# A change to a kernel

A Trainium2 kernel in raw Bass. Each change is traced through the code before it is run; then its result is given, and at the end why.

## The inputs

From the reference program:

~~~python
D_MODEL = 1024
BATCH = 1
SEQ = 512
DEPTH = 1
A_WIDTH = 256
A_GROUPS = 4
A_GDIM = A_WIDTH // A_GROUPS
CHUNK = 128
B_WIDTH = 256
POOL_WINDOWS = (2, 4, 8, 16)
B_GROUPS = len(POOL_WINDOWS)
B_GDIM = B_WIDTH // B_GROUPS
C_HEADS = 4
C_HEAD_DIM = 64
C_VDIM = 2 * C_HEAD_DIM
C_QK_WIDTH = C_HEADS * 2 * C_HEAD_DIM
C_V_WIDTH = C_HEADS * C_VDIM
Q_BLOCK = 128
N_BUCKETS = 32
MAX_EXACT = 16
MAX_DISTANCE = 128
IN_COLS = 2 * A_WIDTH + B_WIDTH + 2 * C_QK_WIDTH + C_V_WIDTH
N_BRANCH = 3
D_FF = 2816
CONV_WIDTH = 3
EPS = 1e-6
MEM_LEN = 256
A_HEADS = 8
A_HEAD_DIM = 64
A_WIDTH_2 = A_HEADS * A_HEAD_DIM
MOBA_BLOCK = 256
MOBA_TOPK = 3
G_HEADS = 4
G_WIDTH = D_MODEL - A_WIDTH_2
G_HEAD_V = G_WIDTH // G_HEADS
G_KEY_WIDTH = G_WIDTH // 2
G_HEAD_K = G_KEY_WIDTH // G_HEADS
G_GATE_RANK = 16
G_GATE_NORM = 16.0
G_CHUNK = 64
MIX_WIDTH = A_WIDTH_2 + G_WIDTH
IN_SPLITS = (A_WIDTH_2, A_WIDTH_2, A_WIDTH_2, G_KEY_WIDTH, G_KEY_WIDTH, G_WIDTH, G_GATE_RANK, G_WIDTH)
X_HEADS = 4
def setup_inputs(seed=0):
    out = dict(first_inputs(seed))
    for name, value in second_inputs(seed + 1).items():
        if name != "x":
            out[name + "_2"] = value
    return out
def setup_inputs(seed=0):
    import zlib
    import numpy as np
    out = dict(_drawn_inputs(seed))
    spreads = {}
    factors = {'b_gate': 8.0,
     'sgu_ln_g': 3.821,
     'sgu_ln_b': 8.0,
     'sgu_b': 2.968,
     'diff_lam': 6.582,
     'conv_b': 8.0,
     'b_gate_2': 2.76,
     'g_norm_2': 3.052,
     'norm_xattn_2': 8.0,
     'norm_mem_2': 7.251,
     'norm_mlp_2': 5.9}
    for name, (base, spread) in spreads.items():
        noise = np.random.default_rng([zlib.crc32(name.encode()), seed]).standard_normal(out[name].shape)
        drawn = base * np.exp(spread * noise) if base else spread * noise
        out[name] = jnp.asarray(drawn.astype(out[name].dtype))
    for name, factor in factors.items():
        out[name] = (out[name] * factor).astype(out[name].dtype)
    return out
~~~

## The kernel

This version passes the check below. Parts that the changes do not touch are left out, as marked.

~~~python
import math
import numpy as np
import concourse.bass as bass
from concourse import mybir
F32 = mybir.dt.float32
F32R = mybir.dt.float32r
U32 = mybir.dt.uint32
ALU = mybir.AluOpType
ACT = mybir.ActivationFunctionType
AX_X = mybir.AxisListType.X
P = 128
D = 1024
KT = D // P
# ... lines 14 to 24 left out
NB = 32
# ... lines 26 to 65 left out
    at = 0
# ... lines 67 to 74 left out
class Panel:
    def __init__(self, first, step=0, i=0):
# ... lines 77 to 80 left out
        self.stage = row % RING
# ... lines 82 to 84 left out
class Counted:
    def __init__(self, sem, before):
        self.sem, self.before = sem, before
    def at(self, n):
        return self.before + n
class Up1:
    def __init__(self, v):
        self.index = P_UP + v
        self.slot = self.index % RING
        self.stage, self.round = self.index % RING, self.index // RING + 1
# ... lines 95 to 98 left out
        self.half = half_of1(c, i)
# ... lines 100 to 108 left out
        self.c, self.j, self.half = c, j, (j // 2) % 2 if j < P6A else j % 2
# ... lines 110 to 129 left out
def weights1(dram, p, r):
    if isinstance(p, Unit1):
        return dram["down1"][p.c, r, :, D * p.half:D * p.half + p.width]
    return dram["up1"][p.number, r]
class Up2:
    def __init__(self, u):
# ... lines 136 to 138 left out
        self.stage, self.round = row % RING, row // RING + 1
class Unit2:
    def __init__(self, c, j):
        self.c, self.j, self.half = c, j, (j // 2) % 2 if j < P6A else j % 2
# ... lines 143 to 147 left out
        self.c, self.half, self.product, self.lap = c, g, product, 2 * c - 1 + g
# ... lines 149 to 155 left out
        self.eng, self.sem, self.n, self.per, self.i = eng, sem, 0, 0, 0
# ... lines 157 to 177 left out
def semaphores(nc):
# ... lines 179 to 181 left out
    (s.panel_done, s.lo_ready, s.hi_ready, s.evac) = named(
        "panel_done lo_ready hi_ready evac")
    (s.steps, s.vec_in, s.consts_in, s.early_in) = named(
        "steps vec_gate_base_in consts_late_base_in early_grow_in")
    (s.line_in, s.lines_out, s.lines_set, s.line_done) = named(
        "line_in lines_out lines_set line_done_x_turned")
    (s.line_copied, s.x_hi, s.x_squared, s.h_ready) = named(
        "line_copied_x_copied x_hi x_squared h_ready")
# ... lines 190 to 250 left out
        "acted2 act2_hi act2_ready final_scaled")
    s.first_in, s.first_hi = named("first_in first_hi")
    (s.mem_scaled, s.silued, s.blank_set) = named(
        "mem_scaled silued blank_set_half_ready_o_rest_og_rest_y_squared")
    s.a_cleared, s.ke_cleared, s.q_scaled, s.qk_product = named("a_cleared ke_cleared q_scaled qk_product")
    (s.xk_hi, s.xk_ready, s.xv_hi, s.xv_ready) = named(
        "xk_hi xk_ready xv_hi xv_ready")
    s.load = named(" ".join(f"load{n}" for n in range(RING)))
# ... lines 259 to 266 stand in the diff
    s.combined1 = Counted(s.va_gelu, 1)
    s.summed1 = Counted(s.v_normed, 1)
    s.taken1 = Counted(s.ln_pow, 1)
# ... lines 270 to 276 stand in the diff
    s.block_copied, s.block_taken = Counted(s.tapped, FT1), Counted(s.conved, FT1)
    s.x_scaled, s.x_combined = Counted(s.gelued, FT1), Counted(s.acted, FT1)
    s.xs_hi, s.xs_ready = Counted(s.act_hi, FT1), Counted(s.act_ready, FT1)
    s.rectified = Counted(s.act_steps, 1)
    s.combined = Counted(s.va_gelu, 1 + FT1 // 2)
    s.summed = Counted(s.v_normed, 1 + sums)
    s.taken = Counted(s.ln_pow, 1 + 6 * CHUNKS1)
    s.seeded = Counted(s.lam_exps, 1 + CHUNKS1)
    s.x_turned = Counted(s.line_done, 1)
# ... lines 286 to 294 stand in the diff
def build(nc, dram, out):
    s = semaphores(nc)
    b = place(nc)
    scratch = nc.dram_tensor("bias_lines", (HEADS, P * LINE), F32).ap()
    line_dram = nc.dram_tensor("bias_line", (HEADS, LINE), F32).ap()
    with nc.Block() as block:
        @block.sync
        def _(sp):
            sync_program(nc, sp, s, b, dram, scratch, out)
        @block.scalar
        def _(act):
            scalar_program(nc, act, s, b, dram, scratch, line_dram, out)
# ... lines 307 to 310 left out
        def _(pool):
            gpsimd_program(nc, pool, s, b, dram)
# ... lines 313 to 316 left out
def place(nc):
    b = Names()
    base = (nc.sbuf_base + 31) // 32 * 32
    def at(name, offset, shape, dt=F32):
        return nc.alloc_sbuf_tensor_at(name, [P] + shape, dt, offset=base + int(offset))
# ... lines 322 to 329 left out
    b.stage = nxt("stage", [RING, D])
    b.wh = nxt("wh", [RING, D], F32R)
    b.wl = nxt("wl", [RING, D], F32R)
# ... lines 333 to 347 left out
    b.pick = nxt("pick", [16], F32R)
# ... lines 349 to 375 left out
    b.onehot = at("onehot", R(96), [T])
    b.tables = at("tables", R(98), [HEADS])
# ... lines 378 to 474 left out
    b.expo = sm[:, 8:24]
# ... lines 476 to 518 left out
def xn_block(b, name):
    part, n = {"X21": (0, 0), "X11": (0, 1), "X11T": (0, 1), "X22": (1, 0), "X12": (1, 1),
               "S1": (0, 0), "S3": (0, 1), "S2": (0, 2), "Q3": (1, 2)}[name]
    return b.xn[part][:, n, :, :]
# ... lines 523 to 532 left out
def x_sum_of(b, product):
    part, n = {Q5: (0, 0), P7: (0, 1), P6: (0, 2), Q3: (1, 1)}[product]
    return b.xn[part][:, n, :, :]
# ... lines 536 to 540 left out
def f32(ap):
    return ap.bitcast(F32)
def parts_of(b, p):
    n = p.index if isinstance(p.index, int) else p.first
    if P_XO <= n < P_FF2:
        return b.wh2[:, p.slot, :], b.wl2[:, p.slot, :]
    if P_PROJ + RING <= n < P_UP:
        return b.wh3[:, p.slot, :], b.wl3[p.slot][:]
    return b.wh[:, p.slot, :], b.wl[:, p.slot, :]
def col(b, name, k):
    at = VEC[name]
    return b.vec[:, bass.ds(at + k, 1)] if not isinstance(k, int) else b.vec[:, at + k:at + k + 1]
def sync_program(nc, sp, s, b, dram, scratch, out):
# ... lines 554 to 573 stand in the diff
        sp.wait_ge(s.lo_ready, u + 1)
        sp.dma_start(b.stage[:, u, :], stream[RING + u]).then_inc(s.load[u], 16)
    sp.dma_start(b.early[:], dram["early"]).then_inc(s.early_in, 16)
    sp.dma_start(b.ws[:], dram["sgu_w"]).then_inc(s.early_in, 16)
    sp.dma_start(b.inv[:], dram["inv_count"]).then_inc(s.early_in, 16)
    sp.dma_start(b.poolw[:], dram["pool_w"]).then_inc(s.early_in, 16)
    for u in range(2, RING):
        sp.wait_ge(s.lo_ready, u + 1)
        sp.dma_start(b.stage[:, u, :], stream[RING + u]).then_inc(s.load[u], 16)
    with sp.Fori(2, P_UP // RING) as g:
        for u in range(RING):
            sp.wait_ge(s.lo_ready, RING * g + u - RING + 1)
            sp.dma_start(b.stage[:, u, :], stream[RING * g + u]).then_inc(s.load[u], 16)
    def load_row(row, before):
        sp.wait_ge(s.lo_ready, before + 1)
        sp.dma_start(b.stage[:, row % RING, :], stream[row]).then_inc(s.load[row % RING], 16)
    def base1(p):
        sp.dma_start(b.raw_sum[:, p.half, 0:p.width], weights1(dram, p, 0)).then_inc(s.base_in1[p.half].sem, 16)
    def block1(p, r):
        sp.dma_start(b.raw1[:, r, p.half, 0:p.width], weights1(dram, p, r)).then_inc(s.block_in1[p.half][r].sem, 16)
# ... lines 594 to 605 left out
    for c in range(CHUNKS1):
        for i in range(GROUPS1[c]):
# ... lines 608 to 616 left out
            sp.wait_ge(s.lo_ready, p.index + 1)
            block1(after, 0)
            sp.wait_ge(s.lo_ready, Block1(c, i, Q3).index + 1)
            block1(after, 2)
            sp.wait_ge(s.lo_ready, Block1(c, i, P7).index + 1)
# ... lines 622 to 624 left out
            sp.wait_ge(s.lo_ready, Block1(c, i, R4).index + 1)
            block1(after, 3)
        if c < CHUNKS1 - 1:
            halves = [half_of1(c + 1, i) for i in range(2)]
            for h in halves:
                sp.wait_ge(s.lo_ready, Unit1(c, P1A + 2 * h).index + 1)
# ... lines 631 to 634 left out
            for r, j in ((1, P7A), (2, Q3A), (3, R4A)):
                for h in halves:
                    sp.wait_ge(s.lo_ready, Unit1(c, j + h).index + 1)
                    block1(next_use1(c, h), r)
    sp.wait_ge(s.panel_done, Block1(CHUNKS1 - 1, GROUPS1[-1] - 1, P7).index + 1)
    for u in range(RING):
        sp.dma_start(b.stage[:, (start + u) % RING, :], stream[start + u]).then_inc(s.load[(start + u) % RING], 16)
# ... lines 642 to 644 left out
    with sp.Fori(lap, end // RING) as g:
        for u in range(RING):
            sp.wait_ge(s.lo_ready, RING * g + (u + UNITS1 - RING + 1))
            sp.dma_start(b.stage[:, u, :], stream[RING * g + u]).then_inc(s.load[u], 16)
    for row in range(end // RING * RING, end + RING):
        load_row(row, row + UNITS1 - RING)
    def weights(c, h, unit, r):
        return dram["down2"][c, r, :, h, :] if unit else dram["up2"][Block2(c, h, P1).number, r]
    def base(c, h, unit):
        sp.dma_start(b.raw_sum[:, h, :], weights(c, h, unit, 0)).then_inc(s.base_in[h].sem, 16)
    def block(c, h, unit, r):
        sp.dma_start(b.raw[:, r, h, :], weights(c, h, unit, r)).then_inc(s.block_in[h][r].sem, 16)
    sp.wait_ge(s.panel_done, P_FF2)
    sp.wait_ge(s.lo_ready, Up2(PLAIN2 - 1).index + 1)
# ... lines 659 to 667 left out
    for c in range(CHUNKS2):
        for h in halves2(c):
            sp.wait_ge(s.lo_ready, Block2(c, h, P1).index + 1)
# ... lines 671 to 673 left out
            for r, product in ((1, P7), (2, Q3), (3, R4)):
                sp.wait_ge(s.lo_ready, Block2(c, h, product).index + 1)
                block(c, h, True, r)
        if c < CHUNKS2 - 1:
            for h in range(2):
                sp.wait_ge(s.lo_ready, Unit2(c, P1A + 2 * h).index + 1)
# ... lines 680 to 683 left out
            for r, j in ((1, P7A), (2, Q3A), (3, R4A)):
                for h in range(2):
                    sp.wait_ge(s.lo_ready, Unit2(c, j + h).index + 1)
                    block(c + 1, h, False, r)
    for t, sem, count in ((2, s.final_scaled, 1), (3, s.rows_scaled.sem, s.rows_scaled.at(1)),
                          (0, s.rows_scaled.sem, s.rows_scaled.at(2)), (1, s.final_scaled, 2)):
        sp.wait_ge(sem, count)
        sp.dma_start(out[P * t:P * t + P, :], b.scaled[:, t, :]).then_inc(s.out_done, 16)
    sp.wait_ge(s.out_done, 16 * TT)
def scalar_program(nc, act, s, b, dram, scratch, line_dram, out):
    A = nc.scalar.activation
    def AR(*args, **kw):
# ... lines 696 to 702 stand in the diff
            act.wait_ge(s.panel_done, p.index - RING + 1)
        A(parts_of(b, p)[0], b.stage[:, p.stage, :], ACT.Copy).then_inc(s.hi_ready, 1)
    def x_parts(k, name, evac, sums=None):
        if sums is not None:
            act.wait_ge(s.sums, sums)
        if evac is not None:
            act.wait_ge(s.evac, evac + 1)
        AR(b.hh[:, k, :], b.x[:, k, :], ACT.Copy, scale=col(b, name, k)).then_inc(s.x_hi, 1)
    def x_square(k, half):
        AR(b.tmp[:, half, :], b.x[:, k, :], ACT.Square).then_inc(s.x_squared, 1)
    def row(n):
# ... lines 714 to 740 stand in the diff
    row(1)
    act.wait_ge(s.evac, E_U + 1)
    A(b.u[:, 0, :], b.u[:, 0, :], ACT.Gelu).then_inc(s.u_ready, 1)
    hi(Panel(P_U + 1 + RING))
    act.wait_ge(s.evac, E_U + 2)
    A(b.u[:, 1, :], b.u[:, 1, :], ACT.Gelu).then_inc(s.u_ready, 1)
    hi(Panel(P_VA + RING))
# ... lines 748 to 755 left out
    act.dma_start(line_dram, b.lines[0:HEADS, :]).then_inc(s.lines_out, 16)
# ... lines 757 to 759 left out
    act.wait_ge(s.lines_out, 16)
    act.dma_start(scratch.rearrange("h (p j) -> h p j", p=P),
                  line_dram.unsqueeze(1).to_broadcast([HEADS, P, LINE])).then_inc(s.lines_out, 16)
# ... lines 763 to 767 left out
    act.wait_ge(s.lines_out, 32)
    def gate(g, half, dst, evac):
        act.wait_ge(s.evac, evac + 1)
        bias = b.half_bg[:, g:g + 1] if isinstance(g, int) else b.half_bg[:, bass.ds(g, 1)]
        AR(dst, b.tmp[:, half, :], ACT.Tanh, bias=bias, scale=0.5).then_inc(s.gated, 1)
# ... lines 773 to 777 left out
    with act.Fori(0, 4) as i:
        act.dma_start(b.bias[:], bias_tile(scratch, i)).then_inc(s.bias_in, 16)
        act.wait_ge(s.evac, E_K + 4)
        AR(b.qh[:], b.qk[:, i, :], ACT.Copy, scale=0.125).then_inc(s.qk_hi, 1)
        AR(b.kh[:], b.qk[:, 4 + i, :], ACT.Copy).then_inc(s.qk_hi, 1)
        act.wait_ge(s.evac, E_V + 4)
        AR(b.vh[:], b.v[:, :, bass.ds(P * i, P)], ACT.Copy).then_inc(s.v_hi, 1)
# ... lines 785 to 804 left out
    for pair in range(2):
# ... lines 806 to 808 left out
        for h in (2 * pair, 2 * pair + 1):
            act.wait_ge(s.o_squared, 2 * pair + h + 1)
            AR(b.osqh[:, h, :], b.osq[:, h, :], ACT.Copy).then_inc(s.o_squared, 1)
    for u in range(8):
# ... lines 813 to 821 left out
        if 3 <= u < 7:
            h = u - 3
            act.wait_ge(s.o_normed, h + 1)
            A(b.ych[:, h, :], b.o[:, h, :], ACT.Copy, scale=b.subln).then_inc(s.yc_hi, 1)
    act.wait_ge(s.yab_ready, 4)
    act.wait_ge(s.yc_ready, 4)
    for i in range(2):
        for u in range(4):
            hi(Panel(P_PROJ + u + RING + RING * i))
            act.wait_ge(s.m_summed, 4 * i + u + 1)
            AR(b.mh[:, 4 * i + u, :], b.tmp[:, 0, :], ACT.Copy, scale=0.5).then_inc(s.m_hi, 1)
# ... lines 833 to 849 left out
    def up_hi1(p):
        act.wait_ge(s.load[p.stage], 16 * p.round)
        act.wait_ge(s.panel_done, p.index - RING + 1)
        A(b.wh[:, p.slot, :], b.stage[:, p.stage, :], ACT.Copy).then_inc(s.hi_ready, 1)
    def block_hi1(p):
# ... lines 855 to 861 left out
        else:
            r = {P1: 0, Q3: 2, P2: 3}[p.product]
            act.wait_ge(s.block_in1[h][r].sem, s.block_in1[h][r].at(16 * p.lap + 16))
        act.wait_ge(s.panel_done, p.index - RING + 1)
        A(b.wh[:, p.slot, 0:p.width], weight_block1(b, p), ACT.Copy).then_inc(s.hi_ready, 1)
# ... lines 867 to 878 left out
    def tap1(j, a, waits):
        act.wait_ge(s.evac, waits)
        act.wait_ge(s.acted, j - j % 2)
        AR(b.cb[:, a, :], b.gb[:, a, :], ACT.Identity, bias=col(b, "conv_b", j),
           scale=col(b, "conv2", j)).then_inc(s.tapped, 1)
# ... lines 884 to 907 left out
    def gain_x(k):
        m, j = divmod(k, 2)
        tokens = lambda ap: ap.rearrange("p (h c) -> p h c", h=2)
        AR(b.xn[j][:, 0:2, m, :], tokens(b.x[:, k, :]), ACT.Copy,
           scale=col(b, "ffn_norm_g", k)).then_inc(s.x_gained.sem, 1)
    def xn_hi(name):
        act.wait_ge(s.xn_ready.sem, s.xn_ready.at(XN_READY.index(name) + 1))
        if name in SUM_STAGE:
            last = max(v for v in range(PLAIN1) if Up1(v).stage == SUM_STAGE[name])
            act.wait_ge(s.lo_ready, Up1(last).index + 1)
# ... lines 918 to 1003 left out
    def next_hi(k):
        AR(b.hh[:, k, :], b.x[:, k, :], ACT.Copy, scale=b.gg[:, k:k + 1]).then_inc(s.x_hi, 1)
    def next_squares(n, k):
        if n > 4:
            act.wait_ge(s.sums, 18 + n - 2)
        AR(b.sq1[:, n % 4, :] if n else b.sumsq[:], b.x[:, k, :], ACT.Square).then_inc(s.x_squared, 1)
        if n > 4:
            act.wait_ge(s.sums2, n - 2)
        AR(b.sq2[:, n % 4, :] if n else b.sum2[:], b.x[:, k, :], ACT.Square,
           scale=col(b, "final_norm_g", k)).then_inc(s.x_second, 1)
# ... lines 1014 to 1028 left out
    block2_scalar(nc, act, s, b, dram, scratch, A, AR, hi, row, x_parts, x_square, residual_loop, exp_pair)
# ... lines 1030 to 1035 left out
def vector_program(nc, dve, s, b):
    V = nc.vector
# ... lines 1038 to 1040 left out
    def lo(p):
        dve.wait_ge(s.hi_ready, p.index + 1)
        wh, wl = parts_of(b, p)
        if isinstance(p.index, int) and p.index == P_GLR:
            rest, stage = gate_rest(wh), gate_rest(b.stage[:, p.stage, :])
            V.tensor_tensor(rest, stage, f32(rest), ALU.subtract).then_inc(s.lo_ready, 1)
            return
        V.tensor_tensor(wl, b.stage[:, p.stage, :], f32(wh), ALU.subtract).then_inc(s.lo_ready, 1)
# ... lines 1049 to 1051 left out
    def x_rest(k, name, count):
        dve.wait_ge(s.x_hi, count)
        scale = b.gg[:, bass.ds(k, 1)] if name == "gg" else col(b, name, k)
        V.scalar_tensor_tensor(b.hl[:, k, :], b.x[:, k, :], scale, f32(b.hh[:, k, :]),
# ... lines 1056 to 1059 left out
        V.tensor_tensor(b.sumsq[:], b.sumsq[:], b.tmp[:, half, :], ALU.add).then_inc(s.sums, 1)
    def mean(n, width=D, eps=1e-6):
        dve.wait_ge(s.col_done, n)
        V.tensor_scalar(b.mean, b.ps[:, 7, 0:4], 1.0 / width, eps, ALU.mult, ALU.add).then_inc(s.mean_ready, 1)
    st.mark(V.memset(b.expo, -0.5))
    V.memset(b.rrow[:], 0.0).then_inc(s.blank_set, 1)
    for buf in (b.xb[:, 0, 0:16], b.xb[:, 1, 0:16], b.s1[:, 0:16], b.s2[:, 0:16]):
# ... lines 1067 to 1087 stand in the diff
    V.tensor_scalar(b.mean, b.sums[:, 0:TT], 1e-6, None, ALU.add).then_inc(s.mean_ready, 1)
    st.mark(V.tensor_scalar(b.half_bg[:], b.vec[:, VEC["b_gate"]:VEC["b_gate"] + 24], 0.5, None, ALU.mult))
    st.mark(V.tensor_scalar(b.subln, col(b, "subln", 0), 1.0 - LAM_INIT, None, ALU.mult))
    st.mark(V.tensor_tensor(b.gg[:], b.vec[:, VEC["final_norm_g"]:VEC["final_norm_g"] + 8],
                            b.vec[:, VEC["norm_mix"]:VEC["norm_mix"] + 8], ALU.mult))
    dve.wait_ge(s.consts_in, 16)
    lo(Panel(P_U + RING))
    dve.wait_ge(s.pow_done, 1)
# ... lines 1096 to 1099 left out
    dve.wait_ge(s.early_in, 64)
# ... lines 1101 to 1243 left out
    for h in range(4):
        dve.wait_ge(s.o_squared, 2 * (h // 2) + h + 3)
        V.tensor_tensor(b.osql[:, h, :], b.osq[:, h, :], f32(b.osqh[:, h, :]), ALU.subtract).then_inc(s.o_rest.sem, 1)
# ... lines 1247 to 1316 left out
    def up_lo1(p):
        dve.wait_ge(s.hi_ready, p.index + 1)
        V.tensor_tensor(b.wl[:, p.slot, :], b.stage[:, p.stage, :], f32(b.wh[:, p.slot, :]),
                        ALU.subtract).then_inc(s.lo_ready, 1)
    def block_lo1(p):
        dve.wait_ge(s.hi_ready, p.index + 1)
        V.tensor_tensor(b.wl[:, p.slot, 0:p.width], weight_block1(b, p), f32(b.wh[:, p.slot, 0:p.width]),
                        ALU.subtract).then_inc(s.lo_ready, 1)
    def second_sum1(p):
        h, w = p.half, p.width
        dve.wait_ge(s.block_in1[h][2].sem, s.block_in1[h][2].at(16 * p.lap + 16))
# ... lines 1328 to 1579 left out
def gpsimd_program(nc, pool, s, b, dram):
    G = nc.gpsimd
    G.memset(b.lines[0:HEADS, T:LINE], NEG).then_inc(s.lines_set, 1)
    def power(n):
        pool.wait_ge(s.mean_ready, n)
        G.tensor_tensor(b.rs, b.mean, b.expo[:, 0:4], ALU.pow).then_inc(s.pow_done, 1)
    power(1)
    pool.wait_ge(s.early_in, 64)
# ... lines 1588 to 1590 left out
    G.tensor_tensor(b.ln_rs, b.ln_var, b.expo[:, 0:4], ALU.pow).then_inc(s.ln_pow, 1)
    pool.wait_ge(s.omean_ready, 1)
    G.tensor_tensor(b.ors, b.omean, b.expo, ALU.pow).then_inc(s.opow_done, 1)
    power(2)
    def add_first1(p):
# ... lines 1596 to 1601 left out
        G.dma_start(b.raw_sum[:, h, 0:p.width], weights1(dram, p, 1), accum_op=ALU.add).then_inc(s.added_in1[h], 16)
    def add_third1(p):
        h = p.half
        pool.wait_ge(s.block_in1[h][1].sem, s.block_in1[h][1].at(16 * p.lap + 16))
        if p.number != 1:
            pool.wait_ge(s.added_in1[h], 32 * p.lap + 16)
        G.dma_start(b.raw1[:, 1, h, 0:p.width], weights1(dram, p, 2), accum_op=ALU.add).then_inc(s.added_in1[h], 16)
# ... lines 1609 to 1624 left out
    G.tensor_tensor(b.rsa, b.mean, b.expo[:, 0:4], ALU.pow).then_inc(s.pow_a, 1)
    pool.wait_ge(s.mean_b, 1)
    G.tensor_tensor(b.rs, b.mean, b.expo[:, 0:4], ALU.pow).then_inc(s.pow_done, 1)
    pool.wait_ge(s.mmean_ready, 1)
    G.tensor_tensor(b.mrs, b.mmean, b.expo[:, 0:MT], ALU.pow).then_inc(s.mpow_done, 1)
# ... lines 1630 to 1635 left out
    for n in range(2):
        pool.wait_ge(s.gmean_ready, n + 1)
        G.tensor_tensor(b.grs[:, 8 * n:8 * n + 8], b.gmean[:, 8 * n:8 * n + 8], b.expo[:, 0:8],
                        ALU.pow).then_inc(s.gpow_done, 1)
    power(4)
    def weights(c, h, unit, r):
        return dram["down2"][c, r, :, h, :] if unit else dram["up2"][Block2(c, h, P1).number, r]
# ... lines 1643 to 1650 left out
    def add_third(c, h, unit):
        lap = lap_of(c, h, unit)
        pool.wait_ge(s.block_in[h][1].sem, s.block_in[h][1].at(16 * lap + 16))
# ... lines 1654 to 1663 left out
    for n, part in enumerate((slice(2, 4), slice(0, 1), slice(1, 2))):
        pool.wait_ge(s.mean_ready, 6 + n)
        G.tensor_tensor(b.rs[:, part], b.mean[:, part], b.expo[:, part], ALU.pow).then_inc(s.pow_done, 1)
def tensor_program(nc, pe, s, b):
    MM = nc.tensor.matmul
    def three(out, wh, wl, xh, xl, start, stop):
        MM(out, wh, xh, start=start, stop=False, skip_group_check=True)
        MM(out, wh, xl, start=False, stop=False, skip_group_check=True)
        return MM(out, wl, xh, start=False, stop=stop, skip_group_check=True)
    def begin(p, e):
        pe.wait_ge(s.lo_ready, p.index + 1)
        if e is not None:
            pe.wait_ge(s.evac, e - 3)
    def w(p, a, n=P):
        wh, wl = parts_of(b, p)
        return wh[:, a:a + n], wl[:, a:a + n]
    def features(p, e, slot, xh=None, xl=None, tiles=range(KT), last=KT, width=T, ready=None, between=None):
        xh, xl = (b.hh, b.hl) if xh is None else (xh, xl)
        begin(p, e)
        for n, k in enumerate(tiles):
# ... lines 1684 to 1687 left out
            wh, wl = w(p, P * n)
            ins = three(b.ps[:, slot, 0:width], wh, wl, xh[:, k, 0:width], xl[:, k, 0:width], k == 0, k == last - 1)
        ins.then_inc(s.panel_done, 1)
    def head_sums(out, high, rest, h):
        MM(out, b.pick[:, 4 * h:4 * h + 4], high[:, h, :], start=h == 0, stop=False)
        return MM(out, b.pick[:, 4 * h:4 * h + 4], rest[:, h, :], start=False, stop=h == 3)
# ... lines 1694 to 1708 left out
    def row(n):
        if n == 3:
            pe.wait_ge(s.rs_ready, 1)
        else:
            pe.wait_ge(s.pow_done, n)
        spread(b.ps[:, 7, :], b.rs).then_inc(s.row_done, 1)
    def x_ready(base):
        return lambda k: pe.wait_ge(s.h_ready, base + k + 1)
# ... lines 1717 to 1733 stand in the diff
                if u == 0:
                    pe.wait_ge(s.h_ready, k + 1)
                wh, wl = w(p, P * k)
                ins = three(b.ps[:, u, :], wh, wl, b.hh[:, k, :], b.hl[:, k, :], k == 0, k == KT - 1)
            if k == KT - 1:
                ins.then_inc(s.panel_done, 1)
    for m in range(2):
# ... lines 1741 to 1744 left out
        for k in range(4 * m, 4 * m + 4):
            if k == 6:
                row(1)
            wh, wl = w(p, 256 * (k - 4 * m), 256)
            for t in range(TT):
                tok = slice(P * t, P * t + P)
                ins = three(b.ps[:, 2 + t // 2, 256 * (t % 2):256 * (t % 2) + 256],
                            b.hh[:, k, tok], b.hl[:, k, tok], wh, wl, k == 0 and t % 2 == 0, k == KT - 1)
# ... lines 1753 to 1769 left out
    for g in range(2):
        part = slice(64 * g, 64 * g + 64)
        for f in range(2):
            ins = MM(b.ps[part, 6 + f, :], b.poolw[part, f, :], b.pool[part, f, :], start=True, stop=True)
            if g:
                ins.then_inc(s.poolmm_done, 1)
    def tokens(first, e0, done, between={}):
        for m in range(4):
            p = Panel(first + m)
            begin(p, None)
            for t in range(TT):
# ... lines 1781 to 1784 left out
                for n in range(2):
                    k = 2 * m + n
                    wh, wl = w(p, 512 * n, 512)
                    tok = slice(P * t, P * t + P)
                    ins = three(b.ps[:, (e0 + t) % 4, :], b.hh[:, k, tok], b.hl[:, k, tok], wh, wl,
# ... lines 1790 to 1794 left out
    def score(i, qb):
# ... lines 1796 to 1799 left out
        for n, (q, k) in enumerate(((b.qh, b.kh), (b.qh, b.kl), (b.ql, b.kh))):
            for c in range(2):
                part = slice(64 * c, 64 * c + 64)
                ins = MM(b.ps[:, 4 + 2 * (qb % 2) + c, 0:width], q[part, tok], k[part, 0:width], start=n == 0,
# ... lines 1804 to 1842 left out
    for u in range(8):
# ... lines 1844 to 1849 left out
        if u == 0:
            for h in range(4):
                pe.wait_ge(s.o_rest.sem, s.o_rest.at(h + 1))
# ... lines 1853 to 1856 left out
    for i in range(2):
        for u in range(4):
# ... lines 1859 to 1861 left out
            for r, (xh, xl, ks) in enumerate(((b.yabh, b.yabl, (0, 1)), (b.yabh, b.yabl, (2, 3)),
# ... lines 1863 to 1869 left out
                for k in ks:
                    wh, wl = w(p, P * n)
                    ins = three(b.ps[:, 4 * (u % 2) + r, :], wh, wl, xh[:, k, :], xl[:, k, :], k == ks[0],
# ... lines 1873 to 1875 left out
    def four_chunks(p0, e0, xh, xl, ready, between):
        for half in range(2):
            for u in range(4):
# ... lines 1879 to 1883 left out
                for k in range(4 * half, 4 * half + 4):
# ... lines 1885 to 1888 left out
                    wh, wl = w(p, P * k)
                    ins = three(b.ps[:, (e0 + u) % 4, :], wh, wl, xh[:, k, :], xl[:, k, :], k == 0, k == KT - 1)
# ... lines 1891 to 1897 left out
    def up1(v):
        p = Up1(v)
        pe.wait_ge(s.lo_ready, p.index + 1)
        pe.wait_ge(s.evac, E_UP - 1 + v if v < 2 else E_UP + max(v - 3, 0))
        for k in range(KT):
# ... lines 1903 to 1908 left out
            ins = three(b.ps[:, v % 4, :], b.wh[:, p.slot, P * k:P * k + P], b.wl[:, p.slot, P * k:P * k + P],
                        b.hh[:, k, :], b.hl[:, k, :], k == 0, k == KT - 1)
        ins.then_inc(s.panel_done, 1)
    def block1(c, i, product, opens=False):
        p = Block1(c, i, product)
        pe.wait_ge(s.lo_ready, p.index + 1)
# ... lines 1915 to 1923 left out
        for m in range(PAIRS2):
            for n in range(2):
                at = M * m + P * n
                ins = three(b.ps[:, bank, M * n:M * n + M], b.wh[:, p.slot, at:at + P], b.wl[:, p.slot, at:at + P],
                            high[:, m, :], low[:, m, :], opens and m == 0 and n == 0, m == PAIRS2 - 1)
        ins.then_inc(s.panel_done, 1)
    def unit1(c, j, opens=False):
        p = Unit1(c, j)
        pe.wait_ge(s.lo_ready, p.index + 1)
        for m in p.pairs:
            if j < P6A:
                pe.wait_ge(s.act_ready, FIRST1[c] + 2 * m + 1 + j % 2)
            for n in range(4):
                at = T * (m % 2) + P * n
                ins = three(b.ps[:, PRODUCT_BANK[j] + n // 2, M * (n % 2):M * (n % 2) + M],
                            b.wh[:, p.slot, at:at + P], b.wl[:, p.slot, at:at + P], b.xch[:, m, COMBINATION[j], :],
# ... lines 1940 to 1992 left out
def block2_scalar(nc, act, s, b, dram, scratch, A, AR, hi, row, x_parts, x_square, residual_loop, exp_pair):
    hi(Panel(P_QA + RING))
    act.dma_start(b.mem[:], dram["mem"]).then_inc(s.mem_in, 16)
    hi(Panel(P_QA + 1 + RING))
    act.wait_ge(s.sums2, 9)
    act.dma_start(b.mem_rows[:], dram["mem_rows"]).then_inc(s.mem_rows_in, 16)
# ... lines 1999 to 2003 left out
    for r in range(2):
        act.dma_start(b.wgu[64 * r:64 * r + 64, :], dram["wgu"]).then_inc(s.gate_in.sem, 16)
    act.wait_ge(s.mem_rows_in, 16)
    for t in range(MT):
        A(b.mem_rows[:, t, :], b.mem_rows[:, t, :], ACT.Square, scale=1.0 / 32,
# ... lines 2009 to 2018 left out
    def pair_parts(i):
# ... lines 2020 to 2023 left out
        AR(b.qh[:], b.qk[:, i, :], ACT.Copy, scale=0.125).then_inc(s.qk_hi, 1)
        AR(b.kh[:], b.qk[:, 4 + i, :], ACT.Copy).then_inc(s.qk_hi, 1)
    def pair_body(i, last):
# ... lines 2027 to 2051 left out
        AR(b.tmp[:, 0, :], b.rg[:, i, :], ACT.Tanh, scale=0.5).then_inc(s.gated, 1)
# ... lines 2053 to 2065 left out
    act.dma_start(b.masks[:], dram["late"].rearrange("p (l q) -> p l q", q=P)).then_inc(s.late_in.sem, 16)
# ... lines 2067 to 2071 left out
    A(b.la[:], b.la[:], ACT.Exp, scale=-1.0).then_inc(s.act_steps, 1)
# ... lines 2073 to 2080 left out
    A(b.ebl, run[:, CHUNK - 1::CHUNK], ACT.Exp, scale=1.0 / 16).then_inc(s.last_exped, 1)
    hi(Panel(P_VG + 1 + RING))
    act.wait_ge(s.kd_shift, 1)
    A(b.diag[:], b.diag[:], ACT.Exp, scale=1.0 / 16).then_inc(s.kd_exped, 1)
    hi(Panel(P_VG + 2 + RING))
    act.wait_ge(s.rs_ready, 1)
    for t in range(TT):
# ... lines 2088 to 2091 left out
        A(b.vg[:, t, :], b.ps[:, (E_VG + t) % 4, :], ACT.Copy, scale=b.rs[:, t:t + 1]).then_inc(s.evac, 1)
    A(b.qb[:].rearrange("p r t -> p (r t)"), run, ACT.Exp, scale=1.0 / 16).then_inc(s.b_exped, 1)
# ... lines 2094 to 2096 left out
    def memory_values(m):
        hi(Panel(P_XV + m + RING))
        if m % 4 == 3:
            act.wait_ge(s.mpow_done, 1)
            for t in range(MT):
                A(b.vx[:, t, 512 * (m // 4):512 * (m // 4) + 512], b.ps[:, (E_XV + 2 * (m // 4) + t) % 4, :],
                  ACT.Copy, scale=b.mrs[:, t:t + 1]).then_inc(s.evac, 1)
    for n, size in enumerate(LEVELS):
        act.wait_ge(s.shifted, n + 1)
        _, first, second = level_views(b.ee[:, n % 2, :], size)
        A(second, second, ACT.Exp, scale=1.0 / 16).then_inc(s.level_exped, 1)
        A(first, first, ACT.Exp, scale=-1.0 / 16).then_inc(s.level_exped, 1)
# ... lines 2109 to 2112 left out
    for h in range(4):
# ... lines 2114 to 2116 left out
        AR(b.gsqh[:, h, :], b.gsq[:, h, :], ACT.Copy).then_inc(s.og_squared, 1)
    act.wait_ge(s.gcol_done, 1)
    A(b.gsum[0:4, :], b.ps[0:4, 4, :], ACT.Copy).then_inc(s.og_squared, 1)
    for h in range(4):
        act.wait_ge(s.og_normed, h + 1)
        A(b.yh2[:, 4 + h, :], b.og[:, h, :], ACT.Copy, scale=b.half_gn).then_inc(s.y_hi, 1)
# ... lines 2123 to 2133 left out
    def xq(j):
# ... lines 2135 to 2137 left out
        A(b.qxh[:, j % 2, :], b.tmp[:, j % 2, :], ACT.Copy, scale=XSCALE).then_inc(s.xq_hi, 1)
# ... lines 2139 to 2180 left out
    def block_hi(p):
# ... lines 2182 to 2188 left out
        else:
            r = {P1: 0, Q3: 2, P2: 3}[p.product]
            act.wait_ge(s.block_in[h][r].sem, s.block_in[h][r].at(16 * p.lap + 16))
        act.wait_ge(s.panel_done, p.index - RING + 1)
        A(b.wh[:, p.slot, :], weight_block(b, p), ACT.Copy).then_inc(s.hi_ready, 1)
# ... lines 2194 to 2197 left out
        to = b.mix[:, 2 * (u % 2):2 * (u % 2) + 2, :]
# ... lines 2199 to 2216 left out
    def scale_x(k):
        m, j = divmod(k, 2)
        tokens = lambda ap: ap.rearrange("p (h c) -> p h c", h=2)
        AR(b.xn[j][:, 0:2, m, :], tokens(b.x[:, k, :]), ACT.Copy,
           scale=col(b, "norm_mlp", k)).then_inc(s.x_scaled.sem, 1)
    def x_sums_hi(product):
        act.wait_ge(s.x_combined.sem, s.x_combined.at(X_SUMS.index(product) + 1))
        act.wait_ge(s.lo_ready, Up2(PLAIN2 - 1).index + 1)
# ... lines 2225 to 2291 left out
    for c in range(CHUNKS2):
# ... lines 2293 to 2332 left out
        if c == CHUNKS2 - 1:
            act.dma_start(b.grow[:], dram["grow"]).then_inc(s.grow_in.sem, 16)
# ... lines 2335 to 2339 left out
    def y_square(n, t, part, to):
        at = 2 * (n % 4)
        if n >= 4:
            act.wait_ge(s.y_squared.sem, s.y_squared.at(n - 3))
        A(b.mix[:, at:at + 2, :], b.y[:, t, part].rearrange("p (h c) -> p h c", c=M), ACT.Square, scale=1.0 / 32,
          accum_out=b.sums[:, to:to + 1]).then_inc(s.y_squared.sem, 1)
    def row_scale(t):
        A(b.scaled[:, t, :], b.scaled[:, t, :], ACT.Copy, scale=b.rs[:, t:t + 1]).then_inc(s.rows_scaled.sem, 1)
# ... lines 2348 to 2366 left out
def block2_vector(nc, dve, s, b, st, lo, evac_row, mean, x_rest, x_sum, residual_loop, score_pair):
    V = nc.vector
# ... lines 2369 to 2420 left out
    def pair_body(i, last):
# ... lines 2422 to 2435 left out
        def out(c):
            dve.wait_ge(s.pv_done, 2 * i + 4 + c + 1)
            part = slice(64 * c, 64 * c + 64)
            V.tensor_copy(b.oa[part, i, :], b.ps[part, 7 if c else 4, :]).then_inc(s.o_evac, 1)
# ... lines 2440 to 2611 left out
    for h in range(4):
# ... lines 2613 to 2615 left out
        V.tensor_tensor(b.gsql[:, h, :], b.gsq[:, h, :], f32(b.gsqh[:, h, :]), ALU.subtract).then_inc(s.og_rest.sem, 1)
# ... lines 2617 to 2648 left out
        for half in range(2):
# ... lines 2650 to 2702 left out
    def block_lo(p):
        dve.wait_ge(s.hi_ready, p.index + 1)
        V.tensor_tensor(b.wl[:, p.slot, :], weight_block(b, p), f32(b.wh[:, p.slot, :]),
                        ALU.subtract).then_inc(s.lo_ready, 1)
    def second_sum(p):
        h = p.half
        dve.wait_ge(s.block_in[h][2].sem, s.block_in[h][2].at(16 * p.lap + 16))
# ... lines 2710 to 2887 left out
    def row_mean(t):
        dve.wait_ge(s.y_squared.sem, s.y_squared.at(7 + t))
# ... lines 2890 to 2903 left out
    dve.wait_ge(s.y_squared.sem, s.y_squared.at(6))
# ... lines 2905 to 2912 left out
def block2_tensor(nc, pe, s, b, MM, three, begin, w, features, head_sums, turn_heads, column_sums, row, spread, x_ready, tokens, score, turn,
# ... lines 2914 to 2928 left out
    for half in (LATER, SOONER):
        for u in range(2):
# ... lines 2931 to 2933 left out
            for k in half:
                if u == 0:
                    pe.wait_ge(s.h_ready, 16 + (k - 4 if half is LATER else k + 4) + 1)
                wh, wl = w(p, P * k)
# ... lines 2938 to 2989 left out
    def logits():
# ... lines 2991 to 2994 left out
        for r in range(2):
            part = slice(64 * r, 64 * r + 64)
# ... lines 2997 to 3002 left out
    for h in range(4):
        part = slice(64 * (h % 2), 64 * (h % 2) + 64)
        MM(b.ps[:, 4 + h, :], b.ones[part, :], b.tmp[part, h // 2, :], start=True, stop=True).then_inc(s.level_done, 1)
    def xv(m):
        p = Panel(P_XV + m)
        begin(p, None)
        half = m // 4
        for t in range(MT):
# ... lines 3011 to 3013 left out
            for n in range(2):
                k = 2 * (m % 4) + n
                wh, wl = w(p, 512 * n, 512)
# ... lines 3017 to 3035 left out
    for level in range(1, len(LEVELS) + 1):
# ... lines 3037 to 3041 left out
        if LEVELS[level - 1] == 1:
            for r in range(2):
                for a in range(2):
                    part = slice(64 * a, 64 * a + 64)
# ... lines 3046 to 3050 left out
        for c in range(2 * TT):
            for a in range(2):
                part = slice(64 * a, 64 * a + 64)
# ... lines 3054 to 3060 left out
    def from_states(r):
        for c in range(1, NC):
            tok = slice(CHUNK * c, CHUNK * c + CHUNK)
            for a in range(2):
                part = slice(64 * a, 64 * a + 64)
# ... lines 3066 to 3073 left out
    def gated_sums():
        pe.wait_ge(s.og_evac, 1)
        for h in range(4):
            pe.wait_ge(s.og_rest.sem, s.og_rest.at(h + 1))
# ... lines 3078 to 3090 left out
    def mix(u, ks, first, last):
# ... lines 3092 to 3094 left out
        for k in ks:
            if u == 0 or k < 4:
                pe.wait_ge(s.y_ready, k + 1)
            wh, wl = w(p, P * k)
# ... lines 3099 to 3174 left out
    def up(u, turned=None):
        p = Up2(u)
        pe.wait_ge(s.lo_ready, p.index + 1)
# ... lines 3178 to 3198 left out
    def block(c, g, product, opens=False):
        p = Block2(c, g, product)
        pe.wait_ge(s.lo_ready, p.index + 1)
# ... lines 3202 to 3211 left out
    def part(p, m, t, first, last):
# ... lines 3213 to 3217 left out
    def unit(c, j, opens=False):
        p = Unit2(c, j)
        pe.wait_ge(s.lo_ready, p.index + 1)
        if (c or p.half) and p.product in (P1, Q5, P7):
# ... lines 3222 to 3281 left out
    pe.wait_ge(s.lo_ready, Unit2(CHUNKS2 - 1, R4B).index + 1)
# ... lines 3283 to 3294 left out
def quarters1(w):
    w = w.reshape(-1, 2, P, 2, T).transpose(1, 3, 2, 0, 4)
    out = np.zeros((CHUNKS1, 4, P, 2 * D), w.dtype)
    for c, (first, n) in enumerate(zip(FIRST1, TILES1)):
        part = w[:, :, :, first // 2:(first + n) // 2].reshape(2, 2, P, -1)
        for r, (j, half) in enumerate(((0, 0), (0, 1), (1, 1), (1, 0))):
# ... lines 3301 to 3316 left out
def shape_constants():
# ... lines 3318 to 3324 left out
    onehot = (bucket[None] == np.arange(NB)[:, None]).astype(np.float32)
# ... lines 3326 to 3332 left out
def layout(a):
# ... lines 3334 to 3336 left out
    stream = [chunk_panels(w_in[:, 0:256]), row_panels(w_in[:, 256:512]), chunk_panels(w_in[:, 512:768]),
# ... lines 3338 to 3355 left out
    consts, inv, onehot = shape_constants()
# ... lines 3357 to 3359 left out
    tables = np.concatenate([a["rel_bias"], a["rp_table_2"]], 1)
# ... lines 3361 to 3379 left out
def kernel(**inputs):
# ... lines 3381 to 3384 left out
    dram = {k[:-5]: nc.dram_tensor(k, v.shape, mybir.dt.from_np(v.dtype), kind="ExternalInput").ap()
# ... lines 3386 to 3390 left out
~~~

## The check

Each version is built for the chip and then run in the instruction-level simulator with its race detector on. The run must end, and the outputs must be finite and agree with the reference within bounds. A version can fail by a data race, a semaphore race, a deadlock, NaN or inf, wrong values, a read of memory that it has not written, or a refusal by the build. The simulator fills memory that was never written with NaN and refuses most reads of bytes that still belong to an earlier tile.

## Change 1, to the kernel above

~~~diff
--- before.py
+++ after.py
@@ -259,8 +259,8 @@
     s.x_in = named(" ".join(f"x_raw_in{n}" for n in range(4)))
     uses = [uses_of1(h) for h in range(2)]
     sums = 2 * sum(GROUPS1) + 4 * CHUNKS1
-    s.block_in1 = ([Counted(sem, 32) for sem in s.x_in],
-                   [Counted(s.line_in, 32), Counted(s.lines_out, 32), Counted(s.first_in, 16), Counted(s.early_in, 64)])
+    s.block_in1 = ([Counted(sem, 48) for sem in s.x_in],
+                   [Counted(s.line_in, 32), Counted(s.lines_out, 32), Counted(s.first_in, 32), Counted(s.early_in, 64)])
     s.base_in1 = Counted(s.consts_in, 16), Counted(s.vec_in, 16)
     s.block_copied1, s.xn_ready = Counted(s.m_summed, KT), Counted(s.yab_written, 4)
     s.x_gained, s.xn_hi, s.xn_lo = Counted(s.m_hi, KT), Counted(s.m_hi, 2 * KT), Counted(s.m_ready, KT)
@@ -270,7 +270,7 @@
     s.seeded1 = Counted(s.lam_exps, 1)
     s.gate_in, s.late_in = Counted(s.vec_in, 16 + 16 * uses[1]), Counted(s.consts_in, 16 + 16 * uses[0])
     s.base_in = Counted(s.consts_in, 32 + 16 * uses[0]), Counted(s.vec_in, 48 + 16 * uses[1])
-    s.block_in = ([Counted(sem, 32 + 16 * uses[0]) for sem in s.x_in],
+    s.block_in = ([Counted(sem, 48 + 16 * uses[0]) for sem in s.x_in],
                   [Counted(sem, 16 * len(range(n, P_FF2 - UNITS1 + PLAIN2, RING))) for n, sem in enumerate(s.load)])
     s.added_in1 = named("added_in0 added_in1")
     s.added_in = [Counted(sem, 32 * n) for sem, n in zip(s.added_in1, uses)]
@@ -286,9 +286,9 @@
     s.x_copied = Counted(s.line_copied, 1)
     s.grow_in = Counted(s.early_in, 64 + 16 * uses[1])
     s.half_ready = Counted(s.blank_set, 1)
-    s.o_rest = Counted(s.blank_set, 2)
-    s.og_rest = Counted(s.blank_set, 6)
-    s.y_squared = Counted(s.blank_set, 10)
+    s.o_rest = Counted(s.blank_set, 3)
+    s.og_rest = Counted(s.blank_set, 7)
+    s.y_squared = Counted(s.blank_set, 11)
     s.rows_scaled = Counted(s.omean_ready, 1)
     s.weighted = Counted(s.ws_masked, 1)
     return s
@@ -554,20 +554,22 @@
     stream = dram["stream"]
     n = stream.shape[0]
     half = D // 2
+    def x_tile(k):
+        sp.dma_start(b.x[:, k, :], dram["x"][:, k, :]).then_inc(s.x_in[k % 4], 16)
     sp.dma_start(b.stage[:, 0, 0:half], stream[0, :, 0:half]).then_inc(s.first_in, 16)
+    for k in range(4):
+        x_tile(k)
     sp.dma_start(b.stage[:, 0, half:D], stream[0, :, half:D]).then_inc(s.load[0], 16)
-    sp.dma_start(b.onehot[0:NB, :], dram["onehot"]).then_inc(s.line_in, 16)
-    sp.dma_start(b.tables[0:NB, :], dram["tables"]).then_inc(s.line_in, 16)
-    for c in range(1, 4):
-        sp.dma_start(b.x[:, 2 * c:2 * c + 2, :], dram["x"][:, 2 * c:2 * c + 2, :]).then_inc(s.x_in[c], 16)
-        if c == 1:
-            sp.dma_start(b.stage[:, 1, :], stream[1]).then_inc(s.load[1], 16)
-    sp.wait_ge(s.load[1], 16)
-    for c in range(4):
-        sp.wait_ge(s.x_in[c], 16)
+    sp.wait_ge(s.first_in, 16)
+    sp.dma_start(b.stage[:, 1, 0:half], stream[1, :, 0:half]).then_inc(s.first_in, 16)
+    for k in range(4, KT):
+        sp.wait_ge(s.x_in[k % 4], 16)
+        x_tile(k)
+    sp.dma_start(b.stage[:, 1, half:D], stream[1, :, half:D]).then_inc(s.load[1], 16)
     for p in range(2, RING):
         sp.dma_start(b.stage[:, p, :], stream[p]).then_inc(s.load[p], 16)
     for t in range(TT):
+        sp.wait_ge(s.x_in[t], 32)
         sp.dma_start(b.rows[:, t, :], dram["rows"][:, t, :]).then_inc(s.x_in[t], 16)
     sp.dma_start(b.consts[:], dram["consts"]).then_inc(s.consts_in, 16)
     for u in range(2):
@@ -696,7 +698,8 @@
         act.wait_ge(s.vec_in, 16)
         return A(*args, **kw)
     act.dma_start(b.vec[:], dram["vec"]).then_inc(s.vec_in, 16)
-    act.dma_start(b.x[:, 0:2, :], dram["x"][:, 0:2, :]).then_inc(s.x_in[0], 16)
+    act.dma_start(b.tables[0:NB, :], dram["tables"]).then_inc(s.line_in, 16)
+    act.dma_start(b.onehot[0:NB, :], dram["onehot"]).then_inc(s.line_in, 16)
     def hi(p):
         act.wait_ge(s.load[p.stage], 16 * p.round)
         if p.first >= RING:
@@ -714,27 +717,27 @@
         act.wait_ge(s.row_done, n)
         A((b.rrow1 if n == 2 else b.rrow)[:], b.ps[:, 7, :], ACT.Copy).then_inc(s.row_ready, 1)
     act.wait_ge(s.steps, 1)
-    AR(b.pick[:, 0:16:5], b.expo[:, 0:4], ACT.Copy, scale=-2.0)
-    AR(b.pick[:, 1:16].rearrange("p (h n) -> p h n", n=5)[:, :, 0:4],
+    A(b.pick[:, 0:16:5], b.expo[:, 0:4], ACT.Copy, scale=-2.0)
+    A(b.pick[:, 1:16].rearrange("p (h n) -> p h n", n=5)[:, :, 0:4],
        b.expo[:, 0:12].rearrange("p (h n) -> p h n", n=4), ACT.Copy, scale=0.0)
     half = D // 2
     act.wait_ge(s.first_in, 16)
     A(b.wh[:, 0, 0:half], b.stage[:, 0, 0:half], ACT.Copy).then_inc(s.first_hi, 1)
-    act.wait_ge(s.load[0], 16)
-    A(b.wh[:, 0, half:D], b.stage[:, 0, half:D], ACT.Copy).then_inc(s.hi_ready, 1)
     act.wait_ge(s.vec_in, 16)
     for k in range(KT):
-        if k % 2 == 0:
-            act.wait_ge(s.x_in[k // 2], 16)
+        act.wait_ge(s.x_in[k % 4], 16 * (k // 4) + 16)
         x_parts(k, "attn_norm_g", None)
         if k == 3:
-            act.wait_ge(s.load[1], 16)
+            act.wait_ge(s.first_in, 32)
             A(b.wh[:, 1, 0:half], b.stage[:, 1, 0:half], ACT.Copy).then_inc(s.first_hi, 1)
-            A(b.wh[:, 1, half:D], b.stage[:, 1, half:D], ACT.Copy).then_inc(s.hi_ready, 1)
+            act.wait_ge(s.load[0], 16)
+            A(b.wh[:, 0, half:D], b.stage[:, 0, half:D], ACT.Copy).then_inc(s.hi_ready, 1)
+    act.wait_ge(s.load[1], 16)
+    A(b.wh[:, 1, half:D], b.stage[:, 1, half:D], ACT.Copy).then_inc(s.hi_ready, 1)
     hi(Panel(2))
     hi(Panel(3))
     for t in range(TT):
-        act.wait_ge(s.x_in[t], 32)
+        act.wait_ge(s.x_in[t], 48)
         A(b.rows[:, t, :], b.rows[:, t, :], ACT.Square, scale=1.0 / 32,
           accum_out=b.sums[:, t:t + 1]).then_inc(s.x_squared, KT // TT)
     hi(Panel(P_U + RING))
@@ -1067,21 +1070,22 @@
         st.mark(V.memset(buf, 0.0))
     half = D // 2
     dve.wait_ge(s.first_hi, 1)
-    V.tensor_tensor(b.wl[:, 0, 0:half], b.stage[:, 0, 0:half], f32(b.wh[:, 0, 0:half]), ALU.subtract)
-    dve.wait_ge(s.hi_ready, 1)
-    V.tensor_tensor(b.wl[:, 0, half:D], b.stage[:, 0, half:D], f32(b.wh[:, 0, half:D]), ALU.subtract).then_inc(s.lo_ready, 1)
+    V.tensor_tensor(b.wl[:, 0, 0:half], b.stage[:, 0, 0:half], f32(b.wh[:, 0, 0:half]),
+                    ALU.subtract).then_inc(s.half_ready.sem, 1)
     dve.wait_ge(s.vec_in, 16)
     for k in range(KT):
-        if k % 2 == 0:
-            dve.wait_ge(s.x_in[k // 2], 16)
+        dve.wait_ge(s.x_in[k % 4], 16 * (k // 4) + 16)
         x_rest(k, "attn_norm_g", k + 1)
         if k == 3:
             dve.wait_ge(s.first_hi, 2)
             V.tensor_tensor(b.wl[:, 1, 0:half], b.stage[:, 1, 0:half], f32(b.wh[:, 1, 0:half]),
                             ALU.subtract).then_inc(s.half_ready.sem, 1)
-            dve.wait_ge(s.hi_ready, 2)
-            V.tensor_tensor(b.wl[:, 1, half:D], b.stage[:, 1, half:D], f32(b.wh[:, 1, half:D]),
+            dve.wait_ge(s.hi_ready, 1)
+            V.tensor_tensor(b.wl[:, 0, half:D], b.stage[:, 0, half:D], f32(b.wh[:, 0, half:D]),
                             ALU.subtract).then_inc(s.lo_ready, 1)
+    dve.wait_ge(s.hi_ready, 2)
+    V.tensor_tensor(b.wl[:, 1, half:D], b.stage[:, 1, half:D], f32(b.wh[:, 1, half:D]),
+                    ALU.subtract).then_inc(s.lo_ready, 1)
     lo(Panel(2))
     lo(Panel(3))
     dve.wait_ge(s.x_squared, KT)
@@ -1717,17 +1721,16 @@
     def blank(width):
         MM(b.ps[:, 5, 0:width], b.rrow[:, 0:P], b.rrow[:, 0:width], start=True, stop=True)
     pe.wait_ge(s.blank_set, 1)
-    for n in range(3):
+    for n in range(2):
         blank(T)
     pe.wait_ge(s.line_in, 32)
     MM(b.ps[0:HEADS, 4, :], b.tables[0:NB, :], b.onehot[0:NB, :], start=True, stop=True).then_inc(s.line_done, 1)
-    pe.wait_ge(s.x_hi, 1)
     blank(M)
     for part in (range(0, 4), range(4, KT)):
         for u in range(2):
             p = Panel(P_U + u)
-            if u == 1 and part.start == 0:
-                pe.wait_ge(s.half_ready.sem, s.half_ready.at(1))
+            if part.start == 0:
+                pe.wait_ge(s.half_ready.sem, s.half_ready.at(u + 1))
             else:
                 begin(p, None)
             for k in part:
~~~

### Trace

1. Hunks in order.
- `block_in1`: base of the four `x_in` goes 32 to 48, of `first_in` 16 to 32.
- `block_in` half 0: base goes to 48 + 16·uses[0].
- `o_rest`, `og_rest`, `y_squared` on `blank_set`: bases become 3, 7, 11.
- SP prologue: x comes in eight tiles on `x_in[k % 4]`; panel 1 is split over `first_in` and `load[1]`; waits move; `rows` waits for 32.
- ACT queue: loads `tables` and `onehot` on `line_in`, no longer x 0:2.
- ACT: `pick` goes through `A`; the order of `wh` halves of panels 0 and 1 changes; rows wait for 48.
- DVE: `wl` half 0 of panel 0 now increments `half_ready.sem`; the second halves of panels 0 and 1 move.
- PE: one blank fewer, the `x_hi` wait is gone, and `half_ready.at(u + 1)` guards both first parts.

2. `x_in` counts. For each c there are tiles c and c+4, 16 each, giving 32, then `rows` t=c, giving 48. ACT waits for 48 before squaring `rows[t]`. The first block load of half 0 then starts from 48, and `at(16 * p.lap + 16)` at lap 0 is 64. The later base adds 16·uses[0] to 48. All three agree.

3. Can a wait on `x_in` pass on a mixture of DMAs? This is the hazard the Trainium skill's page on DMA describes: two DMAs in flight on one semaphore can fill each other's counts. Tile 4 is issued only after `sp.wait_ge(s.x_in[k % 4], 16)`, so 16 is wholly tile 0's. Rows t=0 goes out only after `sp.wait_ge(s.x_in[t], 32)`, so 32 means tiles 0 and 4. By hand in the consumers: k=0 waits for x_in[0]≥16, k=3 for x_in[3]≥16, k=4 for x_in[0]≥32, k=7 for x_in[3]≥32, from `16 * (k // 4) + 16`. DVE uses the same formula. An ACT wait for 16 that happens late sees 32 or 48, which still includes tile 0. No ambiguity remains.

4. `first_in`. Panel 0's first half gives 16. SP waits for 16, then issues panel 1's first half, giving 32. ACT waits for 16 before `wh[:, 0, 0:half]` and for 32 before `wh[:, 1, 0:half]`. The reuse `Counted(s.first_in, 32)` gives 48 at lap 0. `load[0]` and `load[1]` each still receive exactly one 16, from the second halves, so `16 * p.round` in `hi` and the `load`-based bases hold.

5. `line_in`. Two DMAs on the ACT queue increment it by 16 each, possibly in flight together. The only printed early wait is `pe.wait_ge(s.line_in, 32)`, the full total, so overlap is harmless. The base of 32 is unchanged. Does any printed writer of `onehot` at R(96) or `tables` at R(98) depend on SP's queue? Here PE relies on its wait for `line_in` 32, not on queue order, for the data landing, and PE's `line_done` after the matmul is unchanged. The placements of the neighbours at R(...) are in left-out lines. The remaining loads were already unordered against that matmul, so the move opens no new pair that the printed lines show.

6. `blank_set`. DVE increments: `rrow` memset gives 1, `wl[0]` half 0 gives 2, `wl[1]` half 0 gives 3. Then four `o_rest` give 7, four `og_rest` give 11, and `y_squared` continues from 11. The bases 3, 7 and 11 match. The semaphore's own name lists no other user. `half_ready` stays `Counted(s.blank_set, 1)`, so at(1)=2 and at(2)=3.

7. PE first parts. u=0, part 0..3: waits for 2, which follows the DVE subtract of `wl[:, 0, 0:half]`; DVE waited for `first_hi` 1, so ACT's `wh` half is also behind it. k=0..3 reads columns 0 to 511, exactly half=512. Each k waits for `h_ready` k+1. u=1 waits for 3, which covers `wh`/`wl` slot 1 columns 0 to 511 through `first_hi` 2. For part 4..7, `begin` waits for lo_ready 1 for u=0 and 2 for u=1. Do those cover columns 512 to 1023? DVE increments lo_ready to 1 on `wl[:, 0, half:D]` after `hi_ready` 1, and to 2 on `wl[:, 1, half:D]` after `hi_ready` 2. ACT gives hi_ready 1 on panel 0's second half and 2 on panel 1's. The order is consistent on both engines.

8. Is there a cycle? ACT: first half 0, x 0..3, first half 1 (needs first_in 32), panel 0 second half (load[0]), x 4..7, panel 1 second half (load[1]). DVE: first_hi 1, x 0..3 with x_hi 1..4, first_hi 2, hi_ready 1, x 4..7, hi_ready 2. Every DVE wait is met by an ACT instruction in the same sequence, and ACT waits only for DMAs, plus `steps` 1, which the memset of `expo` marks earlier. SP waits only for its own completed DMAs before the `lo_ready` loop. PE is waited for by none of these. No cycle.

9. Reuse of `stage`. SP overwrites `stage[:, 0, :]` after lo_ready 1. Readers are ACT's two halves (before hi_ready 1) and DVE's two subtracts. The first subtract comes earlier on the same queue, and DVE is strict FIFO by the Trainium skill's page on TensorE; its completion is also published by the new increment. Slot 1 is the same with lo_ready 2. Nothing reads either panel's stage afterwards.

10. `pick` through `A`. What is lost is only the wait for `vec_in`. The operands are `b.expo` and immediate scales -2.0 and 0.0; neither reads `vec`. `act.wait_ge(s.steps, 1)` covers `expo`, whose columns 0:12 lie in its 16. The next readers of `vec`, in `x_parts`, follow an explicit `act.wait_ge(s.vec_in, 16)`, and so do DVE's.

11. Removed `pe.wait_ge(s.x_hi, 1)`. The blank behind it reads `rrow` and writes bank 5. `rrow` is ready from `blank_set` 1, and its next writer, `row(1)`, follows PE's `row_done`. The line product is in bank 4, so its evacuation and the blank use different banks. `hh` reads are held by `h_ready`, which follows `x_hi` in DVE. The increment of `h_ready` in `x_rest` is in left-out lines and unchanged.

12. SP's removed waits on `load[1]` and all `x_in`. They stood ahead of the loads of panels 2 and 3 into fresh stage slots, with one printed first load each, and ahead of the `rows` loop. `rows` keeps its own wait. The new operands are DMA slices of 512 fp32 columns, plainly legal, and no memory is added.

13. Weighing. Counts, halves and orders all close. The riskiest new access is PE's read of `wl[:, 0, 0:half]` before any lo_ready; `pe.wait_ge(s.half_ready.sem, s.half_ready.at(u + 1))` with the new increment closes it. The residue is unseen aliasing near R(96). The forecast is a pass.

Verdict before the run: it passes the check (chance of passing: 90 in 100).

### Result

The version passed the check. It also gave the right result on a Trainium2 chip.

## Why change 1 passed

A near version failed with a semaphore race:

~~~text
SemaphoreRace: Activation (I-692) waits for semaphore $250 x_raw_in0 >= 32, which can be met by SP (I-205) (incremented it to 32) and also by SP (I-215) (incremented it to 48): on hardware the wait may pass after either.
~~~

From that version to this one:

~~~diff
--- before.py
+++ after.py
@@ -570,4 +570,5 @@
         sp.dma_start(b.stage[:, p, :], stream[p]).then_inc(s.load[p], 16)
     for t in range(TT):
+        sp.wait_ge(s.x_in[t], 32)
         sp.dma_start(b.rows[:, t, :], dram["rows"][:, t, :]).then_inc(s.x_in[t], 16)
     sp.dma_start(b.consts[:], dram["consts"]).then_inc(s.consts_in, 16)
~~~

The easiest place to break is the four `x_in` semaphores, which now count three DMAs each. Tile k and tile k+4 bring 16 each, and `rows` t brings the last 16, so the totals are 16, 32 and 48. ACT and DVE wait for `16 * (k // 4) + 16`, that is 32 from k = 4 on. That is sound only if the third DMA cannot contribute before the second has landed. `sp.wait_ge(s.x_in[t], 32)` ahead of each `rows` DMA ensures it, as `sp.wait_ge(s.x_in[k % 4], 16)` does between tile k and tile k+4.

The near version lacks only the first of these. Its message names `x_raw_in0 >= 32`, met by SP I-205 (to 32) and SP I-215 (to 48). The differing line makes these likely the tile 4 load and the `rows` t = 0 load. Both could be in flight, and the Trainium skill's page on DMA says that two in-flight DMAs sharing a semaphore can fill each other's counts.

The rule therefore comes from both message and skill page. In the kernel before the change, SP waited for 16 on all four `x_in` before the `rows` loop, and each had only one x DMA. The consumer bases 48, and `blank_set` bases 3, 7 and 11, match the added increments.

The trace in hindsight. The forecast was right. Step 3 decided it: it separates the counts 16, 32 and 48 and quotes both SP waits, one of them the line the near version lacks. Two phrases are false. Step 8: "Every DVE wait is met by an ACT instruction in the same sequence"; the DVE waits on `x_in` are met by SP's DMAs, and there is still no cycle. Step 12: "`rows` keeps its own wait"; that wait is added by this change. Steps 5 and 11 leaned on left-out lines, for the placement near R(96) and for the `h_ready` increment. The passing run and the right chip result settle both doubts for this version. The other counts, 3, 7 and 11 on `blank_set` among them, recount correctly.

To carry over. When a change puts several DMAs on one semaphore, list for each consumer wait which DMAs could supply its count, and check that each DMA the wait does not count is issued only after the counted ones have landed or after the wait itself.
